# A change to a kernel

A Trainium2 kernel in raw Bass. Each change is traced through the code before it is run; then its result is given, and at the end why.

## The inputs

From the reference program:

~~~python
D_MODEL = 1024
BATCH = 1
SEQ = 256
DEPTH = 2
MEM_LEN = 256
RNN_WIDTH = D_MODEL
RNN_BLOCKS = 4
RNN_BLOCK = RNN_WIDTH // RNN_BLOCKS
CONV_WIDTH = 4
LRU_C = 8.0
HEAD_DIM = 64
N_Q_HEADS = D_MODEL // HEAD_DIM
N_KV_HEADS = 2
GROUP = N_Q_HEADS // N_KV_HEADS
ATTN_WIDTH = N_Q_HEADS * HEAD_DIM
KV_WIDTH = N_KV_HEADS * HEAD_DIM
WINDOW = 128
BLOCK = 128
ROPE_THETA = 500000.0
ROT_DIM = HEAD_DIM // 4
IN_COLS = 2 * RNN_WIDTH + ATTN_WIDTH + 2 * KV_WIDTH + 2 * D_MODEL
CROSS_HEADS = 4
CROSS_HEAD_DIM = D_MODEL // CROSS_HEADS
CROSS_WIDTH = CROSS_HEADS * CROSS_HEAD_DIM
D_FF = -(-8 * D_MODEL // (3 * 256)) * 256
LN_EPS = 1e-5
DEEPNORM_ALPHA = (2 * DEPTH) ** 0.25
DEEPNORM_BETA = (8 * DEPTH) ** -0.25
NEG_INF = -1e30
DEPTH_2 = 1
GRID_W = 64
CTX_LEN = 256
MIX_W = D_MODEL
NA_HEADS = 8
NA_HEAD_DIM = 64
NA_W = NA_HEADS * NA_HEAD_DIM
NA_KH = 8
NA_KW = 16
SGU_GROUPS = 8
SGU_W = MIX_W - NA_W
SGU_GROUP_DIM = SGU_W // SGU_GROUPS
SGU_CHUNK = 128
N_GROUPS = 4
def setup_inputs(seed=0):
    out = dict(first_inputs(seed))
    for name, value in second_inputs(seed + 1).items():
        if name != "x":
            out[name + "_2"] = value
    return out
def setup_inputs(seed=0):
    import zlib
    import numpy as np
    out = dict(_drawn_inputs(seed))
    spreads = {}
    factors = {'conv_b': 6.834,
     'b_rg': 42.13,
     'b_ig': 28.933,
     'sinks': 8.0,
     'q_gain_2': 8.0,
     'k_gain_2': 8.0,
     'rpb_2': 8.0,
     'sgu_ln_2': 200.0,
     'sgu_b_2': 200.0,
     'out_gain_2': 70.4,
     'rg_b_2': 200.0,
     're_b_2': 200.0,
     'rg_w_2': 5.676,
     're_w_2': 6.408,
     'w1_2': 4.788,
     'w3_2': 4.336,
     'w2_2': 4.396}
    for name, (base, spread) in spreads.items():
        noise = np.random.default_rng([zlib.crc32(name.encode()), seed]).standard_normal(out[name].shape)
        drawn = base * np.exp(spread * noise) if base else spread * noise
        out[name] = __import__('jax').numpy.asarray(drawn.astype(out[name].dtype))
    for name, factor in factors.items():
        out[name] = (out[name] * factor).astype(out[name].dtype)
    return out
~~~

## The kernel

This version passes the check below. Parts that the changes do not touch are left out, as marked.

~~~python
from contextlib import ExitStack, nullcontext
import numpy as np
import concourse.bass as bass
from concourse import mybir
F = mybir.dt.float32
R = mybir.dt.float32r
I32 = mybir.dt.int32
ALU = mybir.AluOpType
ACT = mybir.ActivationFunctionType
AX = mybir.AxisListType
S = 256
D = 1024
# ... lines 13 to 19 left out
NFAR = NEXP - 2
# ... lines 21 to 28 left out
def stream_plan(summed=None):
    plan = []
    def wide(name, l, col, rows=1024):
        for r in range(0, rows, 512):
            plan.append((name, l, r, 512, ((col, 512),)))
    def by_rows(name, l):
        for r in (0, 512):
            for c in (0, 512):
                plan.append((name, l, r, 512, ((c, 512),)))
    def mlp(a, a2, b, l, n, split, beside=()):
# ... lines 39 to 45 left out
        for c in range(n):
# ... lines 47 to 49 left out
            if split is None and c >= 2:
                per = -(-2 * len(beside) // 8)
                for i in range(per * (c - 2), min(per * (c - 1), 2 * len(beside))):
                    if summed is not None:
                        summed.add(len(plan))
                    plan.append(("w_ada_2", 0, 512 * (i % 2), 512, ((512 * beside[i // 2], 512),)))
        down(n - 1)
    for l in range(DEPTH):
        for c in range(6):
            wide("w_in", l, c * 512)
# ... lines 60 to 62 left out
        for c in range(4):
            wide("w_in", l, 3328 + c * 512)
        for c in range(2):
            wide("w_br_rnn", l, c * 512)
        for c in range(4):
            wide("ckv_w", l, c * 512)
        for c in range(2):
            wide("w_br_attn", l, c * 512)
        by_rows("w_out", l)
        for c in range(2):
            wide("cq_w", l, c * 512)
        by_rows("co_w", l)
        mlp("ffn_wi", "ffn_wi+", "ffn_wo", l, NFC, None, BY_DVE[l])
        if l == 0:
# ... lines 77 to 84 stand in the diff
class Tally:
    def __init__(self, sem, step=1):
        self.sem, self.step, self.n, self.at, self.way = sem, step, 0, {}, None
    def done(self, *key):
        self.n += self.step
        self.here(*key)
        self.here()
        return self.sem, self.step
    def here(self, *key):
        self.at[self.way, key] = self.n
    def value(self, key):
        return self.at.get((self.way, key), self.at.get((None, key)))
# ... lines 97 to 109 left out
    def wait_ge(self, tally, *key):
        value = tally.value(key)
        if value is None:
            assert isinstance(self.e, Dry), key
        elif self.seen.get(tally, 0) < value:
            self.seen[tally] = value
            self.e.wait_ge(tally.sem, value)
class Walk:
    def __init__(self, plan, summed):
# ... lines 119 to 129 left out
        self.slow = self.hold = self.loose = self.between = self.two = self.low_due = False
# ... lines 131 to 180 left out
    def feed(self, k):
        for _ in range(k):
            self.split_half()
# ... lines 184 to 196 left out
    def release(self, n):
        if n in self.split_no:
            self.gone.add(n)
            if not self.slow and not self.hold:
# ... lines 201 to 204 left out
    def tick(self):
# ... lines 206 to 210 left out
        if self.slow and not self.two or self.low_due:
# ... lines 212 to 221 left out
    def saved(self):
        return (dict(self.slot), list(self.slot_unit), set(self.gone), dict(self.until), dict(self.raw),
                list(self.raw_unit), set(self.freed), self.dma, self.split, self.taken, self.half, self.n,
                self.slow, self.hold, self.loose, self.two, self.low_due)
    def restore(self, kept):
        (self.slot, self.slot_unit, self.gone, self.until, self.raw, self.raw_unit, self.freed, self.dma, self.split,
         self.taken, self.half, self.n, self.slow, self.hold, self.loose, self.two, self.low_due) = (
            x.copy() if isinstance(x, (dict, list, set)) else x for x in kept)
    def gemm_rows(self, name, n_src, cols=512, by_src=False, units=None, keep=False, fine=False, mid=None, seq=None,
                  part=None, evac=None):
        per = 2048 // cols
        if units is None:
            units = [self.take(name) for _ in range(8 // per)]
        own = seq is not None
        if not own:
            us, srcs = range(len(units)), range(n_src)
            seq = [(u, i) for i in srcs for u in us] if by_src else [(u, i) for u in us for i in srcs]
        mid_at = 2 if own else len(seq) - 1
        for j, (u, i) in enumerate(seq):
            opens = all(o != i for _, o in seq[:j])
            closes = all(o != i for _, o in seq[j + 1:])
            for kk in range(per):
                if part:
                    part(units[u], u * per + kk, kk, per, i, opens and kk == 0, closes and kk == per - 1)
                if fine and kk == 1:
                    self.tick()
                if mid and kk == 1 and j == mid_at:
                    mid()
            if closes and evac:
                evac(i)
            if all(o != u for o, _ in seq[j + 1:]) and not keep:
                self.release(units[u])
            self.tick()
        return units
    def gemm_tiles(self, name, seq, half_of_unit, part=None, evac=None, at=None, fine=False):
        units, at = {}, at or {}
        half = [half_of_unit(u) for u, _ in seq]
        for j, (u, t) in enumerate(seq):
            if u not in units:
                units[u] = self.take(name)
            this = (half[j], t)
            opens = all((half[i], seq[i][1]) != this for i in range(j))
            closes = all((half[i], seq[i][1]) != this for i in range(j + 1, len(seq)))
            for kk in range(4):
                if part:
                    part(units[u], u, kk, t, opens and kk == 0, closes and kk == 3)
                if fine and kk == 1:
                    self.tick()
                if (j, kk) in at:
                    at[j, kk]()
            if closes and evac:
                evac(half[j], t)
            if all(v != u for v, _ in seq[j + 1:]):
                self.release(units[u])
            self.tick()
            if (j, 4) in at:
                at[j, 4]()
    def gemm_cols(self, name, part=None, evac=None):
        units = [self.take(name) for _ in range(2)]
        for u, n in enumerate(units):
            for ct in range(4):
                for kk in range(4):
                    if part:
                        part(n, u * 4 + kk, kk, ct)
                if u == 1 and ct % 2 == 1 and evac:
                    evac(ct // 2)
# ... lines 288 to 291 left out
    def cond_quarters(self, part=None):
        for u in range(2):
            n = self.take("w_ada_2")
            for kk in range(4):
                if part:
                    part(n, u, kk)
# ... lines 298 to 301 left out
    def mlp(self, nch, up, down, held, turn_hidden, up_part=None, hidden=None, down_part=None, lead=None):
# ... lines 303 to 307 left out
        def up_chunk(c):
            units = [self.take(up) for _ in range(2)]
            for u, t in ((0, 0), (0, 1), (1, 0), (1, 1)):
# ... lines 311 to 321 left out
                if t == 1:
                    if c == nch - 1 and held:
                        self.hold = True
# ... lines 325 to 375 left out
    def experts(self, pick=None, up_part=None, turn_hidden=None, hidden=None, down_part=None, scatter=None,
                combine=None, fetch=None, beside=()):
# ... lines 378 to 386 left out
        self.slow = True
# ... lines 388 to 393 left out
        for c in range(2 * NEXP):
# ... lines 395 to 405 left out
            if c in beside:
                beside[c]()
# ... lines 408 to 424 left out
def build(nc, ins, outs):
    ctx = ExitStack()
    with ctx:
        def sb(name, shape, dt=F, room=ctx):
            return room.enter_context(nc.sbuf_tensor(name, shape, dt))
# ... lines 430 to 435 left out
        PA = [sb(f"P0{k}", [128, 8, S], R) for k in "hl"]
        PB = [sb(f"P1{k}", [128, 8, S], R) for k in "hl"]
        memT = sb("memT", [128, 8, S])
        arena = sb("arena", [128, 6144])
# ... lines 440 to 443 left out
        vec_ = sb("vec", [128, 2 * NVEC + 66])
# ... lines 445 to 460 left out
        with ExitStack() as mid_room:
            mid = sb("mid", [128, 14336 - 10240], room=mid_room)
        with ExitStack() as mid_room:
            mid_pair = [sb(f"mid{k}", [128, 2048], R, mid_room) for k in "hl"]
# ... lines 465 to 479 left out
        mm = Tally(sem("s_sums_done"))
        act = Tally(sem("s_act_done"))
        vec = Tally(sem("s_vec_done"))
# ... lines 483 to 494 left out
        def arr(off, *shape, mid=mid):
# ... lines 496 to 498 left out
            home, o = next((x, o) for x, o in ((end, 14336), (mid, 10240), (tail, 6144), (arena, 0)) if off >= o)
# ... lines 500 to 565 left out
        bias = arr(A_GATE, 2, 8, 256, mid=mid2)
# ... lines 567 to 572 left out
        mo = [arr(512 * i, 512) for i in range(4)]
        xs_f, sq_y = arr(2560, 2, D), arr(5120, D)
        y_tmp = arr(A_GATE, 1024, mid=mid2)
# ... lines 576 to 579 left out
        rows = [flat(p[:, :, :]).rearrange("p (t d) -> p t d", t=2) for p in PA]
# ... lines 581 to 624 left out
            j = W.slot[n][0]
            return slots[j] if j < SPL else [p[:, :] for p in W.extra]
        def half_of(W, n, f):
            c = slice(f * 1024, (f + 1) * 1024)
            return [x[:, c] for x in slot_of(W, n)], raws[W.raw[n]][:, c]
        def flat_pair(pair):
# ... lines 631 to 636 stand in the diff
                    14: [("sc", 2)], 15: [("tp", 1)], 16: [("w", 1)], 17: [("tp", 2), ("tq", 3)], 18: [("w", 2), ("sc", 3)],
                    21: [("tp", 3)], 22: [("w", 3)]}
        LINKS_ACT = {7: [("tq", 0)], 9: [("ex", 0), ("nz", 0)], 11: [("tp", 0), ("tq", 1)], 12: [("o", 0)],
                     13: [("ex", 1), ("tq", 2), ("nz", 1)], 15: [("ex", 2), ("tp", 1), ("nz", 2)], 16: [("o", 1)],
                     17: [("tp", 2), ("tq", 3)], 18: [("o", 2)], 19: [("ex", 3)], 20: [("nz", 3)], 21: [("tp", 3)],
                     22: [("o", 3)]}
# ... lines 643 to 651 left out
        def fed(W, more, *when):
            at = {x: (lambda: W.feed(1)) for x in when}
            at.update(more)
            return at
        CQ_FED = ((0, 4), (1, 0), (2, 4), (3, 1), (3, 4), (4, 4), (5, 1), (5, 4), (6, 4), (7, 1), (7, 4))
# ... lines 657 to 659 left out
        def two_ways(waits, W, sparse, dense, emptied=None):
# ... lines 661 to 680 left out
        def mixer_pairs(l):
            return ((PA, PB), (PB, PA))[l]
        def block_pairs(l):
            return {0: (PB, PA), 1: (PA, PB), "d": (PB, PA)}[l]
        def tensor(e):
# ... lines 686 to 725 left out
            def to_columns(tag, src, waits, tb=(7, 6), n=8):
                turns(tag, src, lambda g: ((vec, "fm", *tag, g),), waits, tb, n)
            def to_affine(tag, src, waits, tb=(7, 6), n=8, off=0, early=False):
                turns(tag, src, lambda g: ((act if (g + off) % 2 == 0 or early else vec, "aff", *tag, g),), waits, tb, n)
            def rows_part(tag, x, ready, bank_of, by, cols=512):
                def part(n, k, kk, per, i, first, last):
                    b = bank_of(i)
                    unit_there(n, kk, per)
                    ready(i, k)
                    if first:
                        bank(b, *by(i))
                    m = mm3(banks[b][:, 0:cols], part_of(x, slice(None), k, slice(i * 128, (i + 1) * 128)),
                            part_of(view(n, per), slice(None), kk), first, last)
                    if kk == per - 1:
                        m.then_inc(*mm.done(*((*tag, i) if last else ())))
                        mm.here("unit", n)
                return part
            def cols_part(tag, x, ready, bank2, by):
                def part(n, k, kk, ct):
# ... lines 745 to 749 left out
                    m = mm3(banks[b][:, j * 256:j * 256 + 256],
                            part_of(view(n, 4), slice(None), kk, slice(ct * 128, (ct + 1) * 128)),
                            part_of(x, slice(None), k), k == 0 and j == 0, k == 7, skip=True)
# ... lines 753 to 755 left out
                return part
            def tiles_part(tag, x, ready, places, bank_of, by):
                def part(n, u, kk, t, opens, closes):
                    c, k = places[0](u), 4 * places[1](u) + kk
                    b = bank_of(c, t)
                    unit_there(n, kk, 4)
                    ready(t, k)
                    if opens:
                        bank(b, by(c, t))
                    m = mm3(banks[b][:, :], part_of(x, slice(None), k, slice(t * 128, (t + 1) * 128)),
                            part_of(view(n, 4), slice(None), kk), opens, closes)
                    if kk == 3:
                        m.then_inc(*mm.done(*((*tag, c, t) if closes else ())))
                        mm.here("unit", n)
                return part
            def columns_ready(tag):
                def ready(t, k):
                    pe.wait_ge(vec, "fm", *tag(t), k // 4)
                return ready
            def cond_part(l, which, b):
                def part(n, u, kk):
# ... lines 777 to 785 left out
                return part
            def norm_turn(l, which, b, b2, early):
# ... lines 788 to 795 left out
                W.hold = False
# ... lines 797 to 819 left out
            def mixer(l):
                x, y = ((PA, PB), (PB, PA))[l]
                mm.here("phase", l)
                def x_ready(t, k):
                    pe.wait_ge(vec, "fm", *(("n", 0, 3, t) if l else ("x", t)), k // 4)
# ... lines 825 to 833 left out
                for c in range(3):
                    if c == 2 and l == 0:
                        W.side.append(mem_columns())
                    W.gemm_rows("w_in", 2, 256 if c == 2 else 512,
                                part=rows_part(("qkv", l, c), x, x_ready, lambda t: t if c == 2 else 2 * c + t,
# ... lines 839 to 857 left out
                for c in range(4):
                    W.gemm_rows("w_in", 2, part=rows_part(("sg", l, c), x, x_ready, lambda t: 2 * (c % 2) + t,
# ... lines 860 to 864 left out
                W.slow = W.two = True
                for c in range(2):
                    W.gemm_rows("w_br_rnn", 2, part=rows_part(
# ... lines 868 to 875 left out
                for c in range(2):
                    W.gemm_rows("ckv_w", 2, part=rows_part(
# ... lines 878 to 881 left out
                W.slow = W.two = False
# ... lines 883 to 888 left out
                for c in range(2):
                    if c:
                        W.side.append(merged(0))
                    W.gemm_rows("w_br_attn", 2, part=rows_part(
# ... lines 893 to 897 left out
                def mg_ready(t, k):
                    pe.wait_ge(vec, "fm", "mg", l, k // 4, t, 0)
# ... lines 900 to 903 left out
                def hold():
                    W.hold = True
# ... lines 906 to 908 left out
                W.gemm_tiles("w_out", OUT_SEQ, OUT_AT[0], tiles_part(
                    ("res", l, 1), x, mg_ready, OUT_AT, lambda c, t: c + 2 * t, lambda c, t: (vec, "res", l, 1, t, c)),
                    at={(1, 4): room, (2, 4): hold, (6, 0): first_turn, (7, 4): lambda: W.feed(1)})
# ... lines 912 to 980 left out
            def cross(l):
                x, y = ((PB, PA), (PA, PB))[l]
                def q_ready(t, k):
                    pe.wait_ge(vec, "fm", "n", l, 1, t, k // 4)
# ... lines 985 to 1025 left out
                W.gemm_tiles("cq_w", IN_SEQ, IN_AT[0], tiles_part(
                    ("cq", l), x, q_ready, IN_AT, lambda c, t: 2 * c + t, lambda c, t: (act, "cq", l, 2 * c + t)),
                    at=fed(W, {(1, 2): second_turn}, *CQ_FED), fine=True)
# ... lines 1029 to 1038 left out
                W.gemm_tiles("co_w", OUT_SEQ, OUT_AT[0], tiles_part(
                    ("res", l, 2), y, o_ready, OUT_AT, lambda c, t: c + 2 * t, lambda c, t: (vec, "res", l, 2, t, c)),
                    at={(0, 1): lambda: W.feed(1), (2, 4): loose, (6, 0): first_turn, (7, 4): lambda: W.feed(1)}, fine=True)
                W.finish_side()
            def mlp(l, nch, up, down, x, y, ready, held):
                def second_turn():
                    norm_columns(l, 2, 1, True, (7, 0))
                def free():
                    W.hold = False
# ... lines 1048 to 1059 left out
                def up_part(c, n, u, t, behind=None):
                    b = 4 + (2 * c + t) % 3
                    for kk in range(4):
# ... lines 1063 to 1067 left out
                        m = mm3(banks[b][:, :], part_of(x, slice(None), k, slice(t * 128, (t + 1) * 128)),
                                part_of(view(n, 4), slice(None), kk), k == 0, k == 7)
# ... lines 1070 to 1074 left out
                def down_part(c, n, t):
                    p = c % 2
                    for hf in range(2):
                        b = 2 * hf + t
                        for k in range(2):
# ... lines 1080 to 1083 left out
                            m = mm3(banks[b][:, :], part_of(y, slice(None), 2 * p + k, slice(t * 128, (t + 1) * 128)),
                                    part_of(view(n, 2), slice(None), k, slice(hf * 512, (hf + 1) * 512)),
# ... lines 1086 to 1097 left out
            for l in range(DEPTH):
# ... lines 1099 to 1117 left out
                x, y = ((PB, PA), (PA, PB))[l]
                def mlp_ready(t, k):
                    pe.wait_ge(vec, "fm", "n", l, 2, t, k // 4)
# ... lines 1121 to 1124 left out
            W.open_slot(flat_pair(PB), first_of("w_out_2"))
# ... lines 1126 to 1144 left out
            def ctx_ready(t, k):
                pe.wait_ge(vec, "fm", "ctx", 1, 1, 0)
            ku = W.gemm_rows("w_in_2", 2, keep=True, evac=lambda t: heads(t), part=rows_part(
                ("k2", 0), cT, ctx_ready, lambda t: 4 + t, lambda t: ((vec, "nb", t),)))
            vu = W.gemm_rows("w_in_2", 2, keep=True, part=rows_part(
# ... lines 1150 to 1163 left out
            W.hold, W.pace = False, 1
            x2_ready = columns_ready(lambda t: ("x2", t))
            W.gemm_rows("w_in_2", 2, units=ku, evac=lambda t: heads(2 + t), part=rows_part(
                ("k2", 1), PA, x2_ready, lambda t: 2 + t, lambda t: ((vec, "nb", 2 + t),)))
            W.gemm_rows("w_in_2", 2, evac=lambda t: heads(4 + t), part=rows_part(
                ("q2",), PA, x2_ready, lambda t: t, lambda t: ((vec, "nb", 4 + t),)))
            mm.here("ph2")
            issued["ph2"] = W.dma
# ... lines 1172 to 1204 left out
                m.then_inc(*mm.done("gm", t))
            def cond_rows(i):
                c, b = (4, 5, 10, 11)[i], i % 2
                pe.wait_ge(vec, "sumc", c)
                bank(b, (vec, "rows", i))
                e.matmul(banks[b][:, :], allone[:, :], sums(c), start=True, stop=True).then_inc(*mm.done("rows", i))
# ... lines 1211 to 1217 stand in the diff
                    if i >= 5:
                        weigh2(i - 5)
                    if 3 <= i < n + 3:
                        turn2(i - 3)
                    if i < n and i % 2 == 0:
                        scores2(i)
                    for f, *at in beside.get(i, ()):
                        f(*at)
                    yield
            W.side.append(attention2())
            W.gemm_rows("w_in_2", 2, part=rows_part(("vs",), PA, x2_ready, lambda t: 2 + t, lambda t: ((act, "vs", t),)))
            W.gemm_rows("w_in_2", 2, units=vu, part=rows_part(
                ("v2", 1), PA, x2_ready, lambda t: t, lambda t: ((act, "v2", 1, t),)))
            W.gemm_rows("w_in_2", 2, fine=True, part=rows_part(
                ("u",), PA, x2_ready, lambda t: 2 + t, lambda t: ((act, "u", t),)))
            mm.here("x2_free")
            W.finish_side()
            mm.here("merge")
            W.raw_unit += [None] * 2
# ... lines 1237 to 1256 stand in the diff
            W.slow, W.hold = True, False
            W.feed(3)
            def router(t):
                o = slice(128 * t, 128 * t + 128)
                pe.wait_ge(vec, "fm", "f", t, 1)
                pe.wait_ge(vec, "rws")
                bank(t, (act, "lgT", t))
                for k in range(8):
                    m = mm3(banks[t][0:20, 0:128], [rwh[:, k, :], rwl[:, k, :]], part_of(PB, slice(None), k, o), k == 0, k == 7)
                m.then_inc(*mm.done("lgT", t))
            def turn_rows(t, bs):
                pe.wait_ge(vec, "fm", "f", t, 1)
# ... lines 1269 to 1303 left out
            def sparse():
                W.loose = True
                for k in range(8):
                    pe.wait_ge(vec, "at", 0)
# ... lines 1308 to 1313 left out
                for k in range(8):
                    pe.wait_ge(vec, "at", 1)
# ... lines 1316 to 1319 left out
                W.extra = flat_pair(PA)
                def up_part(c, n, u):
                    x, i, b = c // 2, c % 2, (4, 5, 0)[c % 3]
                    for kk in range(4):
# ... lines 1324 to 1328 left out
                        m = mm3(banks[b][:, :], part_of(x_of(x), slice(None), k), part_of(view(n, 4), slice(None), kk),
# ... lines 1330 to 1339 left out
                def down_part(c, n):
                    x, i = c // 2, c % 2
                    for hf in range(2):
                        b = ((6, 4) if x == NEXP - 1 else (3, 6) if x % 2 else (2, 1))[hf]
                        for k in range(2):
# ... lines 1345 to 1348 left out
                            m = mm3(banks[b][:, :], part_of(hid, slice(None), 2 * i + k),
                                    part_of(view(n, 2), slice(None), k, slice(hf * 512, (hf + 1) * 512)),
# ... lines 1351 to 1365 left out
                W.experts(up_part=up_part, turn_hidden=turn_hidden, down_part=down_part, scatter=scatter,
                          beside={2 * NFAR - 2: lambda: onehots_back(NFAR), 2 * NFAR: lambda: onehots_back(NFAR + 1)})
            def dense():
                mm.here("mlp", "d")
                def f_ready(t, k):
                    pe.wait_ge(vec, "fm", "f", t, k // 4)
                mlp("d", 2 * NEXP, "w1_2", "w2_2", PB, PA, f_ready, False)
            two_ways(pe, W, sparse, dense, emptied)
        def scalar(e):
# ... lines 1375 to 1395 left out
            def to_columns(tag, dst, t, waits, tb=(7, 6), n=8, k0=0, scale=1.0):
                for g in range(n // 4):
# ... lines 1398 to 1400 left out
                    put(dst[0][:, k:k + 4, t * 128:(t + 1) * 128], ps4(tb[g % len(tb)]), ACT.Copy, "fm", *tag, g, scale=scale)
            def to_affine(tag, dst, t, waits, scale, shift, tmp, tb=(7, 6), n=8, k0=0, off=0, early=False):
                for g in range(n // 4):
# ... lines 1404 to 1417 left out
                    put(dst[0][:, k:k + 4, t * 128:(t + 1) * 128], q, ACT.Copy, "fm", *tag, g)
                    tmp_by[i] = ("fm", *tag, g)
# ... lines 1420 to 1422 left out
            def norm_turn(l, which, b, dst, after, early):
# ... lines 1424 to 1435 left out
                W.hold = False
                W.pump()
                W.side.append(iter([None] * 2))
            def mixer(l):
# ... lines 1440 to 1466 left out
                for c in range(2):
                    W.gemm_cols("w_in", evac=lambda j: xr(c, j))
                for c in range(2):
                    W.gemm_cols("w_in", evac=lambda j: gr(c, j))
                for c in range(3):
                    if c == 2 and l == 0:
                        W.side.append(mem_columns())
                    W.gemm_rows("w_in", 2, 256 if c == 2 else 512, evac=lambda t: to_qkv(c, t))
# ... lines 1475 to 1483 left out
                def recurrence():
# ... lines 1485 to 1493 left out
                    for i in range(2):
                        s_ = slice(4 * i, 4 * i + 4)
                        ac.wait_ge(vec, *(("rnn_out", l, 0) if i else ("mult", l, 3)))
                        put(tn[:, s_, :], tn[:, s_, :], ACT.Sqrt, "sqrt", l, i)
# ... lines 1498 to 1502 left out
                        put(y[0][:, s_, :], xc[:, s_, :], ACT.Copy, "rnn", l, i)
# ... lines 1504 to 1552 left out
                def hold():
                    W.hold = True
# ... lines 1555 to 1557 left out
                W.gemm_tiles("w_out", OUT_SEQ, OUT_AT[0],
                             at={(1, 4): room, (2, 4): hold, (6, 0): first_turn, (7, 4): lambda: W.feed(1)})
            def attention(l, x, y, e0):
# ... lines 1561 to 1578 left out
                def scores(i):
                    t, h0, nh = groups[i]
                    s_, o = Sb[i % 3].rearrange("p (a b) -> p a b", a=nh), 16 * t + h0
                    ac.wait_ge(vec, "nm", l, i)
                    for j in range(nh):
                        put(s_[:, j, :], s_[:, j, :], ACT.Exp, "exp", l, i, bias=nm[:, o + 2 * j:o + 2 * j + 1],
# ... lines 1585 to 1606 left out
            def cross(l):
# ... lines 1608 to 1644 left out
                W.gemm_tiles("cq_w", IN_SEQ, IN_AT[0], evac=to_q, at=fed(W, {(1, 2): second_turn}, *CQ_FED), fine=True)
# ... lines 1646 to 1651 left out
                W.gemm_tiles("co_w", OUT_SEQ, OUT_AT[0], at={
                    (0, 1): lambda: W.feed(1), (2, 4): loose, (6, 0): first_turn, (7, 4): lambda: W.feed(1)}, fine=True)
                W.finish_side()
            def mlp(l, nch, up, down, held):
# ... lines 1656 to 1671 left out
                def free():
                    W.hold = False
# ... lines 1674 to 1681 left out
            for t in range(2):
                to_columns(("x", t), PA, t, [])
# ... lines 1684 to 1724 left out
            W.open_slot(flat_pair(PB), first_of("w_out_2"))
            W.extra_after = ("last_mlp",)
            ph = [(mm, "mlp_end", 1), (vec, "fm", "ctx", 1, 1, 0)]
# ... lines 1728 to 1755 left out
            ku = W.gemm_rows("w_in_2", 2, keep=True, evac=lambda t: heads(t, ("k2", 0, t), 4 + t))
            vu = W.gemm_rows("w_in_2", 2, keep=True, evac=lambda t: to_v(0, t))
            for t in range(2):
                to_affine(("x2", t), PA, t, ph, cols[:, 8:16], cols[:, 0:8], arr(5120, 1024), (5, 4))
            W.hold, W.pace = False, 1
            W.gemm_rows("w_in_2", 2, units=ku, evac=lambda t: heads(2 + t, ("k2", 1, t), 2 + t))
            W.gemm_rows("w_in_2", 2, evac=lambda t: heads(4 + t, ("q2", t), t))
            act.here("ph2")
            ph2 = at_all("ph2")
# ... lines 1765 to 1767 left out
            def turn2(i):
# ... lines 1769 to 1771 left out
                wait_for(ph2)
                put(PT2[i % 3], ps4(7), ACT.Copy, "pT2", i)
            square_before = [("hsq", 5)]
            def square(key, i, x, after):
                ac.wait_ge(vec, *after)
                ac.wait_ge(vec, "hsum", 5)
                wait_for(ph2)
# ... lines 1779 to 1781 left out
            def gelu_v():
# ... lines 1783 to 1785 left out
            def gate_u(t):
                ac.wait_ge(mm, "u", t)
                ac.wait_ge(vec, "rows", 0)
                ac.wait_ge(vec, "rows", 3)
                put(ub[:, t, :], banks[2 + t][:, :], ACT.Gelu_apprx_tanh, "u", t)
            def gate_out(t):
# ... lines 1792 to 1799 stand in the diff
                    if i >= 5 and items[i - 5][1] == 7:
                        t = items[i - 5][0]
                        square(("na", t), 4 + 2 * t, ona[:, t, :], ("na", t))
                    if 3 <= i < n + 3:
                        turn2(i - 3)
                    if i < n:
                        scores2(i)
                    for f, *at in beside.get(i, ()):
                        f(*at)
# ... lines 1809 to 1814 left out
            W.gemm_rows("w_in_2", 2, evac=to_vs)
            W.gemm_rows("w_in_2", 2, units=vu, evac=lambda t: to_v(1, t))
            W.gemm_rows("w_in_2", 2, fine=True)
            W.finish_side()
            act.here("merge")
            merge = at_all("merge")
            W.raw_unit += [None] * 2
            W.load()
            def f_columns(t, early):
# ... lines 1824 to 1836 stand in the diff
            def router(t):
                ac.wait_ge(mm, "lgT", t)
                wait_for(merge)
                put(lgT[:, 128 * t:128 * t + 128], banks[t][0:20, 0:128], ACT.Copy, "lgT", t)
            def turn_rows(t, bs):
                for i, b in enumerate(bs):
# ... lines 1843 to 1856 left out
            def sparse():
# ... lines 1858 to 1875 left out
                W.extra, W.extra_after = flat_pair(PA), ("all_rows",)
# ... lines 1877 to 1896 left out
                def down_part(c, n):
# ... lines 1898 to 1900 left out
                    for hf in range(2):
                        b = ((6, 4) if x == NEXP - 1 else (3, 6) if x % 2 else (2, 1))[hf]
                        o = slice(hf * 512, (hf + 1) * 512)
# ... lines 1904 to 1922 left out
                W.experts(pick, hidden=hidden, turn_hidden=turn_hidden, down_part=down_part, combine=combine,
                          beside={2 * NFAR - 2: lambda: onehots_back(NFAR), 2 * NFAR: lambda: onehots_back(NFAR + 1)})
# ... lines 1925 to 1928 left out
        def vector(e):
# ... lines 1930 to 1975 left out
            def to_columns(tag, dst, t, tb=(7, 6), n=8, k0=0, scale=None):
                for g in range(n // 4):
                    k, ps = k0 + 4 * g, ps4(tb[g % len(tb)])
                    hi, lo = (p[:, k:k + 4, t * 128:(t + 1) * 128] for p in dst)
                    ve.wait_ge(act, "fm", *tag, g)
                    if scale is None:
                        tt(lo, ps, f32(hi), ALU.subtract, "fm", *tag, g)
                    else:
                        stt(lo, ps, scale, f32(hi), ALU.mult, ALU.subtract, "fm", *tag, g)
            def to_affine(tag, dst, t, waits, scale, shift, tmp, tb=(7, 6), n=8, k0=0, off=0, early=False):
                lows = []
                for g in range(n // 4):
# ... lines 1988 to 1997 left out
                    def low_part(g=g, i=i, k=k, q=q):
                        hi, lo = (p[:, k:k + 4, t * 128:(t + 1) * 128] for p in dst)
                        ve.wait_ge(act, "fm", *tag, g)
                        tt(lo, q, f32(hi), ALU.subtract, "fm", *tag, g)
                        tmp_by[i] = ("fm", *tag, g)
# ... lines 2003 to 2020 left out
            def norm_turn(l, which, b2, dst, after, lows):
# ... lines 2022 to 2031 left out
                W.hold = False
# ... lines 2033 to 2087 left out
            def mixer(l):
# ... lines 2089 to 2119 left out
                for t in range(2):
                    x1, x2 = k3[:, t, :, 0:8], k3[:, t, :, 8:16]
                    c, s_ = (bcast_mid(rope[:, t, i, :], 18) for i in range(2))
# ... lines 2123 to 2140 left out
                def recurrence():
                    for i in range(4):
                        s_ = slice(2 * i, 2 * i + 2)
# ... lines 2144 to 2150 left out
                    for i in range(2):
                        s_ = slice(4 * i, 4 * i + 4)
# ... lines 2153 to 2219 left out
                def hold():
                    W.hold = True
# ... lines 2222 to 2224 left out
                W.gemm_tiles("w_out", OUT_SEQ, OUT_AT[0], evac=lambda c, t: ln_half(
                    l, 1, t, c, c + 2 * t, (lows[1], lambda: W.feed(1)) if t else None),
                    at={(1, 4): room, (2, 4): hold, (6, 0): first_turn, (6, 4): lambda: lows[0]()})
            def attention(l, x, y, e0):
# ... lines 2229 to 2240 left out
                def scores(i):
# ... lines 2242 to 2244 left out
                    ps, s_ = (x.rearrange("p (a b) -> p a b", a=nh) for x in (banks[b][:, :], Sb[i % 3]))
# ... lines 2246 to 2297 left out
            def cross(l):
# ... lines 2299 to 2307 left out
                def outs(i, t, hp):
                    s_ = slice(4 * hp, 4 * hp + 4)
                    ve.wait_ge(act, "o", l, i)
                    tt(y[1][:, s_, t * 128:(t + 1) * 128], ps4(7), f32(y[0][:, s_, t * 128:(t + 1) * 128]), ALU.subtract, "o", l, i)
                lows = []
                def second_turn():
                    lows.extend(norm_columns(l, 1, 1, x, (mm, "br_end", l), True))
# ... lines 2315 to 2317 left out
                W.gemm_tiles("cq_w", IN_SEQ, IN_AT[0], at=fed(W, {
# ... lines 2319 to 2325 left out
                W.gemm_tiles("co_w", OUT_SEQ, OUT_AT[0], evac=lambda c, t: ln_half(
                    l, 2, t, c, c + 2 * t, (lows[1], lambda: W.feed(1)) if t else None),
                    at={(0, 1): lambda: W.feed(1), (1, 4): lambda: norm_rows(l, 1, 1), (2, 4): loose,
                        (6, 0): first_turn, (6, 4): lambda: lows[0]()}, fine=True)
                W.finish_side()
            def mlp(l, nch, up, down, held, share_of=None):
# ... lines 2332 to 2343 left out
                def turn_hidden(c):
                    s_ = slice(2 * (c % 2), 2 * (c % 2) + 2)
                    ve.wait_ge(act, "hT", l, c)
                    tt(y[1][:, s_, :], ps2(7), f32(y[0][:, s_, :]), ALU.subtract, "hT", l, c)
# ... lines 2348 to 2350 left out
                def free():
                    W.hold = False
# ... lines 2353 to 2355 left out
            for t in range(2):
                to_columns(("x", t), PA, t)
# ... lines 2358 to 2418 left out
            W.open_slot(flat_pair(PB), first_of("w_out_2"))
            ph = [(mm, "mlp_end", 1), (vec, "fm", "ctx", 1, 1, 0)]
# ... lines 2421 to 2466 left out
            ku = W.gemm_rows("w_in_2", 2, keep=True, evac=lambda t: heads(t, 4 + t))
            vu = W.gemm_rows("w_in_2", 2, keep=True, evac=to_v)
# ... lines 2469 to 2473 left out
            for t in range(2):
                to_affine(("x2", t), PA, t, ph, cols[:, 8:16], cols[:, 0:8], arr(5120, 1024), (5, 4))
            W.hold, W.pace = False, 1
            W.gemm_rows("w_in_2", 2, units=ku, evac=lambda t: heads(2 + t, 2 + t))
            W.gemm_rows("w_in_2", 2, evac=lambda t: heads(4 + t, t))
            vec.here("ph2")
            ph2 = at_all("ph2")
            def scores2(i):
                t, hd = items[i]
                s_, b = S2[i % 4], 4 + i % 2
# ... lines 2484 to 2487 left out
                wait_for(ph2)
                stt(s_[:, 0:256], banks[b][:, 0:256], 0.125, bias[:, t, hd, :], ALU.mult, ALU.add)
                ts(s_[:, 256:512], banks[b][:, 256:512], 0.125, None, ALU.mult, None, "sc2", i)
                ve.wait_ge(vec, "sc2", i)
                red(mx2[:, i:i + 1], s_, ALU.max, "before")
# ... lines 2493 to 2531 left out
            def gate_out(t):
# ... lines 2533 to 2537 left out
            def cond_rows(i):
                o = gab[:, i // 2, (i % 2) * 512:(i % 2) * 512 + 512]
                ve.wait_ge(mm, "rows", i)
                ve.wait_ge(landed["gab0"])
                ve.wait_ge(landed["gab1"])
                tt(o, o, banks[i % 2][:, :], ALU.add, "rows", i)
            def y_columns(t, g, b, after, tmp=y_tmp):
# ... lines 2545 to 2552 stand in the diff
                for i in range(n + 5):
                    step[0] = i
                    for f, *at in late[i]:
                        f(*at)
                    if i >= 5:
# ... lines 2558 to 2561 left out
                    for f, *at in beside.get(i, ()):
                        f(*at)
# ... lines 2564 to 2569 left out
            for i in (len(items) + 5, len(items) + 6):
                for f, *at in late[i]:
                    f(*at)
            vec.here("merge")
            merge = at_all("merge")
            W.raw_unit += [None] * 2
            W.load()
            def f_columns(t, early):
                return to_affine(("f", t), PB, t, [(mm, "unit", W.slot_unit[SPL]), (vec, "cols", 1)], cols[:, 40:48],
# ... lines 2579 to 2585 stand in the diff
                tt(o, banks[2 * c + t][:, :], gab[:, 0, s_], ALU.mult, "mo", t, c)
                ve.wait_ge(vec, "mo", t, c)
                tt(h[:, t, s_], h[:, t, s_], o, ALU.add, "h2", t, c)
                ve.wait_ge(vec, "h2", t, c)
                e.bn_stats(ln_st(t)[:, c, :], h[:, t, s_]).then_inc(*vec.done("before"))
                if c:
                    o, v = 16 * t, smv(16 * t + 4, 1)
                    chain()
                    e.bn_aggr(smv(o, 2), flat(ln_st(t))).then_inc(*vec.done("before"))
                    chain()
                    stt(v, smv(o, 1), smv(o, 1), smv(o + 1, 1), ALU.mult, ALU.add, "before")
                    chain()
                    ts(v, v, EPS, None, ALU.add, None, "feps", t)
                    if t:
                        f_lows[0]()
                    ve.wait_ge(pool, "fpow", t)
# ... lines 2602 to 2614 stand in the diff
            for j in range(4):
                ts(count[:, j * 128:(j + 1) * 128], iota, float(128 * j + 1), None, ALU.add, None, "count")
            W.feed(2)
            ve.wait_ge(mm, "lg")
            ve.wait_ge(landed["rb0"])
            ve.wait_ge(landed["rb1"])
# ... lines 2621 to 2667 left out
            e.tensor_tensor_scan(ends, ones[:, 0:16], cnt, 0.0, ALU.mult, ALU.add).then_inc(*vec.done("before"))
# ... lines 2669 to 2681 left out
            for t in range(2):
                ts(Pall[:, t, :], count, first[:, t:t + 1], None, ALU.is_equal, None, "before")
                chain()
                stt(Pall[:, t, :], count, second[:, t:t + 1], f32(Pall[:, t, :]), ALU.is_equal, ALU.add, "at", t)
# ... lines 2686 to 2713 left out
            def sparse():
# ... lines 2715 to 2746 left out
                W.extra = flat_pair(PA)
# ... lines 2748 to 2764 left out
                def turn_hidden(c):
                    s_ = slice(2 * (c % 2), 2 * (c % 2) + 2)
                    ve.wait_ge(act, "ehT", c)
                    tt(hid[1][:, s_], halves(banks[7][:, 0:256]), f32(hid[0][:, s_]), ALU.subtract, "ehT", c)
                def down_part(c, n):
# ... lines 2770 to 2772 left out
                    for hf in range(2):
                        b = ((6, 4) if x == NEXP - 1 else (3, 6) if x % 2 else (2, 1))[hf]
                        o = slice(hf * 512, (hf + 1) * 512)
# ... lines 2776 to 2783 left out
                def places():
                    for i, at in enumerate((first, second)):
                        if i:
                            ve.wait_ge(vec, "idx", 1)
                        ts(smv(660, 2), at, -1.0, None, ALU.add, None, "before")
# ... lines 2789 to 2804 left out
                W.experts(pick, hidden=hidden, turn_hidden=turn_hidden, down_part=down_part, combine=combine,
                          beside={2 * NFAR - 6: places, 2 * NFAR - 4: lambda: onehot(NFAR), 2 * NFAR - 2: lambda: onehot(NFAR + 1)})
                for t in range(2):
                    for n in range(2):
                        s_, o = slice(n * 512, (n + 1) * 512), arr(512 * (2 * n + t), 512)
                        ve.wait_ge(mm, "eacc", NEXP - 1, t, n)
                        tt(o, banks[2 * n + t][:, :], gab[:, 1, s_], ALU.mult, "fin", t, n)
                        if n:
                            ve.wait_ge(vec, "fin", t, n)
                            ve.wait_ge(pool, "h", t)
                            tt(h[:, t, s_], h[:, t, s_], o, ALU.add, "out", t, n)
            def dense():
# ... lines 2817 to 2819 left out
                for t in range(2):
                    for n in range(2):
                        s_, o = slice(n * 512, (n + 1) * 512), arr(4096 + 512 * (2 * n + t), 512)
                        ve.wait_ge(mm, "acc", "d", t, n)
                        tt(o, banks[2 * n + t][:, :], gab[:, 1, s_], ALU.mult, "res", "d", 3, t, n)
                        if n:
                            ve.wait_ge(vec, "res", "d", 3, t, n)
                            tt(h[:, t, s_], h[:, t, s_], o, ALU.add, "dout", t, n)
            two_ways(ve, W, sparse, dense)
        def gpsimd(e):
# ... lines 2830 to 2841 left out
            for l in range(DEPTH):
                pool.here("phase", l)
                for i in range(4):
                    po.wait_ge(act, "w_ig", l, 7)
                    po.wait_ge(vec, "conv", l, 2 * i + 1)
                    s_ = slice(2 * i, 2 * i + 2)
                    e.tensor_tensor(gi[:, s_, :], gi[:, s_, :], xc[:, s_, :], ALU.mult).then_inc(*pool.done("gi", l, i))
# ... lines 2849 to 3088 left out
~~~

## The check

Each version is built for the chip and then run in the instruction-level simulator with its race detector on. The run must end, and the outputs must be finite and agree with the reference within bounds. A version can fail by a data race, a semaphore race, a deadlock, NaN or inf, wrong values, a read of memory that it has not written, or a refusal by the build. The simulator fills memory that was never written with NaN and refuses most reads of bytes that still belong to an earlier tile.

## Change 1, to the kernel above

~~~diff
--- before.py
+++ after.py
@@ -77,8 +77,7 @@
             wide("w_ada_2", 0, BY_PE * 512)
     for c in (1, 2, 0, 4, 3):
         wide("w_in_2", 0, c * 512)
-    for c in range(2):
-        wide("w_out_2", 0, c * 512)
+    by_rows("w_out_2", 0)
     mlp("w1_2", "w3_2", "w2_2", 0, 2 * NEXP, 2)
     return plan
 NVEC = 112
@@ -631,6 +630,7 @@
             return [flat(p[:, :, :]) for p in pair]
         def first_of(name, l=0):
             return next(n for n, u in enumerate(plan) if u[:2] == (name, l))
+        MIX_SEQ = ((0, 0), (1, 0), (2, 0), (0, 1), (1, 1), (3, 0), (2, 1), (3, 1))
         OUT_AT, IN_AT = (lambda u: u % 2, lambda u: u // 2), (lambda u: u // 2, lambda u: u % 2)
         quarters_of = [(t, hp) for hp in range(2) for t in range(2)]
         LINKS_PE = {7: [("tq", 0)], 8: [("sc", 0)], 11: [("tp", 0), ("tq", 1)], 12: [("w", 0), ("sc", 1)], 13: [("tq", 2)],
@@ -1211,7 +1211,7 @@
             def y_columns(t, g, b):
                 to_affine(("y2", t, g), (vb if g else ona)[:, t, :], ((vec, "rms", "sg" if g else "na", t),), (b,), 4, off=g)
             beside = {7: [(gate_mix, 0)], 8: [(gate_mix, 1)], 10: [(cond_rows, 1)], 11: [(cond_rows, 2)], 12: [(cond_rows, 3)],
-                      13: [(cond_rows, 0)], 18: [(y_columns, 0, 0, 4)], 20: [(y_columns, 0, 1, 2), (y_columns, 1, 1, 3)]}
+                      13: [(cond_rows, 0)], 18: [(y_columns, 0, 0, 4)]}
             def attention2():
                 n = len(items)
                 for i in range(n + 5):
@@ -1237,20 +1237,20 @@
             issued["merge"] = W.dma
             W.load()
             def y2_ready(t, k):
-                g = k // 4
-                pe.wait_ge(vec, "fm", "y2", t, g, 0)
+                pe.wait_ge(vec, "fm", "y2", t, k // 4, 0)
             def f_columns(t, early):
                 to_affine(("f", t), xs_f[:, t, :], ((vec, "fn", t),), early=early)
+            def gated():
+                y_columns(0, 1, 7)
+                y_columns(1, 1, 5)
+                y_columns(1, 0, 4)
+            def hold():
+                W.hold = True
             W.slow = False
             issued["cst"] = W.dma
-            W.gemm_rows("w_out_2", 2, seq=((0, 0), (1, 0), (1, 1), (0, 1)), mid=lambda: y_columns(1, 0, 5),
-                        part=rows_part(("mo", 0), PA, y2_ready, lambda t: t, lambda t: ((vec, "mo", t, 0),)))
-            W.slow = True
-            def merged2(t):
-                if t:
-                    W.slow, W.hold = False, True
-            W.gemm_rows("w_out_2", 2, by_src=True, mid=lambda: f_columns(0, True), evac=merged2,
-                        part=rows_part(("mo", 1), PA, y2_ready, lambda t: 2 + t, lambda t: ((vec, "mo", t, 1),)))
+            W.gemm_tiles("w_out_2", MIX_SEQ, OUT_AT[0], tiles_part(
+                ("mo",), PA, y2_ready, OUT_AT, lambda c, t: 2 * c + t, lambda c, t: (vec, "mo", t, c)),
+                at={(1, 4): gated, (4, 4): hold, (6, 4): lambda: W.feed(1), (7, 1): lambda: f_columns(0, True)})
             mm.here("y2_free")
             keep_up(4, 16)
             f_columns(1, False)
@@ -1792,8 +1792,14 @@
                 square(("sg", t), 5 + 2 * t, vb[:, t, :], ("go", t))
             def y_columns(t, g, b, after, tmp=y_tmp):
                 to_affine(("y2", t, g), PA, t, [(mm, "x2_free"), *at_all(after)], ogain, None, tmp, (b,), 4, 4 * g, g)
-            beside = {2: [(gelu_v,)], 16: [(gate_u, 0), (gate_u, 1)], 17: [(gate_out, 0), (gate_out, 1)],
-                      18: [(y_columns, 0, 0, 4, "ph2")], 20: [(y_columns, 0, 1, 2, "ph2"), (y_columns, 1, 1, 3, "ph2")]}
+            beside = {2: [(gelu_v,)], 18: [(y_columns, 0, 0, 4, "ph2"), (gate_u, 0), (gate_u, 1)],
+                      19: [(gate_out, 0), (gate_out, 1)]}
+            def gated():
+                y_columns(0, 1, 7, "merge", sq_y)
+                y_columns(1, 1, 5, "merge", sq_y)
+                y_columns(1, 0, 4, "merge", sq_y)
+            def hold():
+                W.hold = True
             def attention2():
                 n = len(items)
                 for i in range(n + 5):
@@ -1824,13 +1830,8 @@
                 to_affine(("f", t), PB, t, [(mm, "unit", W.slot_unit[SPL]), (vec, "cols", 1)], cols[:, 40:48], cols[:, 32:40],
                           arr(0, 1024), early=early)
             W.slow = False
-            W.gemm_rows("w_out_2", 2, seq=((0, 0), (1, 0), (1, 1), (0, 1)),
-                        mid=lambda: y_columns(1, 0, 5, "merge", sq_y))
-            W.slow = True
-            def merged2(t):
-                if t:
-                    W.slow, W.hold = False, True
-            W.gemm_rows("w_out_2", 2, by_src=True, mid=lambda: f_columns(0, True), evac=merged2)
+            W.gemm_tiles("w_out_2", MIX_SEQ, OUT_AT[0], at={
+                (1, 4): gated, (4, 4): hold, (6, 4): lambda: W.feed(1), (7, 1): lambda: f_columns(0, True)})
             f_columns(1, False)
             W.slow, W.hold = True, False
             W.feed(2)
@@ -2545,8 +2546,13 @@
                 to_affine(("y2", t, g), PA, t, [(mm, "x2_free"), *at_all(after)], ogain, None, tmp, (b,), 4, 4 * g, g)
             beside = {3: [(gate_stats, 0)], 4: [(gate_norm, 0), (gate_stats, 1)], 5: [(gate_norm, 1)], 8: [(gate_add, 0)],
                       9: [(gate_add, 1)], 10: [(cond_rows, 1)], 11: [(cond_rows, 2)], 12: [(cond_rows, 3)], 13: [(cond_rows, 0)],
-                      17: [(gate_out, 0), (gate_out, 1)], 18: [(y_columns, 0, 0, 4, "ph2")],
-                      20: [(y_columns, 0, 1, 2, "ph2"), (y_columns, 1, 1, 3, "ph2")]}
+                      18: [(y_columns, 0, 0, 4, "ph2"), (gate_out, 0), (gate_out, 1)]}
+            def gated():
+                y_columns(0, 1, 7, "merge", sq_y)
+                y_columns(1, 1, 5, "merge", sq_y)
+                y_columns(1, 0, 4, "merge", sq_y)
+            def hold():
+                W.hold = True
             late, step = [[] for _ in range(len(items) + 7)], [0]
             def attention2():
                 n = len(items)
@@ -2579,7 +2585,7 @@
                                  cols[:, 32:40], arr(0, 1024), early=early)
             f_lows = []
             def merged2(c, t):
-                s_, o = slice(c * 512, (c + 1) * 512), mo[2 * c + t]
+                s_, o = slice(c * 512, (c + 1) * 512), mo[3 if t else 2 * c]
                 ve.wait_ge(mm, "mo", c, t)
                 ve.wait_ge(vec, "rows", 0)
                 wait_for(merge)
@@ -2602,13 +2608,9 @@
                     ts(xs_f[:, t, :], h[:, t, :], smv(o + 5, 1), None, ALU.mult, None, "fn", t)
                     if t:
                         f_lows[1]()
-                        W.slow, W.hold = False, True
             W.slow = False
-            W.gemm_rows("w_out_2", 2, seq=((0, 0), (1, 0), (1, 1), (0, 1)), mid=lambda: y_columns(1, 0, 5, "merge", sq_y),
-                        evac=lambda t: merged2(0, t))
-            W.slow = True
-            W.gemm_rows("w_out_2", 2, by_src=True, mid=lambda: f_lows.extend(f_columns(0, True)),
-                        evac=lambda t: merged2(1, t))
+            W.gemm_tiles("w_out_2", MIX_SEQ, OUT_AT[0], evac=merged2, at={
+                (1, 4): gated, (4, 4): hold, (6, 4): lambda: W.feed(1), (7, 1): lambda: f_lows.extend(f_columns(0, True))})
             f_columns(1, False)
             W.slow, W.hold = True, False
             ve.wait_ge(landed["cst"])
~~~

### Trace

1. Hunks in order.
 - Plan: `w_out_2` goes from two `wide` columns to `by_rows`, four units either way.
 - `MIX_SEQ` is added.
 - PE: `beside` loses its step-20 entry. `gated` transposes y2(0,1), (1,1), (1,0) into banks 7, 5, 4. Two `gemm_rows` become one `gemm_tiles` over banks 0 to 3.
 - ACT: `gate_u` moves 16→18, behind `y_columns`; `gate_out` moves 17→19. The same `gated`, `hold` and `gemm_tiles` appear.
 - DVE: `gate_out` moves 17→18; the same `gated` appears; `mo[2 * c + t]` becomes `mo[3 if t else 2 * c]`; `W.slow, W.hold` leaves `merged2`; the `gemm_tiles` call has `evac=merged2`.

2. Plan against indices. `by_rows` appends (r0,c0), (r0,c1), (r512,c0), (r512,c1), so unit u has column u%2 and row block u//2. `OUT_AT` is exactly `u % 2`, `u // 2`, and `k = 4 * places[1](u) + kk`. Each unit is still 512 rows by 512 columns, read as `view(n, 4)`. `first_of("w_out_2")` names the same index and the plan length is unchanged. Weights and contraction rows agree.

3. `MIX_SEQ` by hand, as (c,t):
 - j0 (0,0) k0–3, opens.
 - j1 (1,0), opens.
 - j2 (0,0) k4–7, closes.
 - j3 (0,1), opens.
 - j4 (1,1), opens.
 - j5 unit 3, (1,0), closes.
 - j6 (0,1), closes.
 - j7 (1,1), closes.

 Every pair gets k 0–7 once, with one start and one stop. Banks 2c+t are 0, 2, 1, 3, one per group, so no group's first matmul clears another's written bits. The Trainium skill's PSUM page makes that clearing a per-bank matter, and here banks are not shared.

4. Names. `tiles_part` with tag `("mo",)` signals `mm.done("mo", c, t)`; `merged2` waits `(mm, "mo", c, t)`. `gemm_tiles` calls `evac(half[j], t)`, which is `merged2(c, t)`. The bank release is `(vec, "mo", t, c)`, and `tt(... "mo", t, c)` makes it. `bank(b, by(c, t))` takes a single tuple, and the new lambda gives one. All match.

5. Can PE stop on y2? j0 and j1 need y2(0,0), produced at side step 18. `gated` runs at (1,4), before j2 needs y2(0,1) and j3 needs y2(1,0). Its PE waits are `rms` of sg 0, sg 1 and na 1; DVE emits those in its side steps or in late slots 21 and 22, ahead of its own `gated`. No wait points forward.

6. Late list: could `gate_out` at 18 push past the end? The list has 16+7=23 entries. Its body is left out. The na square of t=1 comes at step 20 and must fit in 21 and 22, so a chain of the same kind from 18 would end near 20. Nothing printed shows an overrun.

7. ACT step 18 now has `y_columns`, waiting `(mm, "x2_free")`, ahead of `gate_u`. Does anything before `x2_free` on PE need act "u"? Banks 2 and 3 passed to y2 at the old step 20, and that entry is gone; they now pass to "mo", after `x2_free`. The three gemms have 4, 4 and (with `fine`) 8 ticks; if a tick is one side step, steps 0–15 lie before `x2_free`. PE's step 18 transpose needs na 0 and the release of bank 4. Then ACT goes y2(0,0), `gate_u`, then `gate_out` at 19; DVE goes y2(0,0) low part, then `gate_out`, which feeds ACT's square. Both engines meet in that order, with no cycle.

8. `sq_y` as scratch for three turns. With off=1, (0,1) and (1,1) are scaled by DVE; with off=0, (1,0) is scaled by ACT. `q2T` uses these words earlier. The list passed is `at_all("merge")`, and PE records `merge` after `finish_side`, hence after its last read of `q2T`. The second odd turn overwrites the first's half: DVE's low part waits `(act, "fm", ...)`, so ACT's read is done, and `tmp_by[i]` records DVE's own read. Whether a load after merge lands in that half is left out.

9. `vb` is now read by PE after `merge`, where before it was read at step 20. Could something overwrite it? `merged2` writes `mo` only after mm "mo" of j2, and all `gated` transposes precede j2 in PE order; the tensor engine page says matmuls complete in program order. The two added raw buffers are loaded after merge; their address and that of `vb` are left out. `ona` was already read at that time by y_columns(1,0). This remains the riskiest read.

10. `mo` mapping: (0,0)→mo[0], (1,0)→mo[2], both t=1 →mo[3]. `f_columns(0, True)` uses `arr(0,1024)`, which is mo[0] and mo[1]. With the new order (0,1) is merged after t=0 and could meet that scratch, but mo[3] is words 1536–2047, clear of it. mo[0]'s read precedes "fn",0 in DVE, with `ve.wait_ge(vec, "h2", t, c)` after it; PE waits "fn" and ACT waits PE. Reuse of mo[3] by (1,1) follows the wait on "h2",1,0. Ordered.

11. `f_lows`: filled at (7,1), inside the kk loop. `f_lows[0]()` is called in merged2(1,1), after kk=3 of j7. Two entries exist for n=8. `bn_aggr` runs under `if c:`, after c=0 of the same t (j2 before j5, j6 before j7). Fine. PE at (7,1) waits "fn",0, emitted at j5 and depending on pool "fpow",0 only.

12. Banks for the turns: 7 then f_columns on 7 and 6; 5 and 4 come from scores and y2(0,0). Every one goes through a tracked release, so no engine reads a bank that PE writes.

13. Walk state: all three engines have `hold` at (4,4), `feed(1)` at (6,4) and f_columns at (7,1), with `W.slow` False throughout. Units 0, 1 and 2 are live together until j3, three at once as in the `w_out` order. Units 0 and 1 release before hold, in the same way on each engine. The body of `split_half`, which `feed` calls, is left out; the call sites agree. PB is guarded by `(mm, "unit", W.slot_unit[SPL])`.

14. Weighing: order, names, banks and scratch all close. What stays open is the address of `vb` against loads issued at merge, and one more `feed`. The riskiest new access is PE's late read of `vb`; its order against `mo` is closed by `gated` at (1,4). A pass is forecast.

Verdict before the run: it passes the check (chance of passing: 75 in 100).

### Result

The version passed the check.

## Why change 1 passed

A near version failed with a data race:

~~~text
RaceCondition: Single-core race (core 0)
WRITE(arena) without proper synchronization with prior op READ(arena) which is DVE instruction #1232, but this WRITE is only synchronized with DVE instructions through #1230.
Prior Instruction I-6574 : DVE TensorTensor wait:S[s_vec_done]>=873 out=[dt.float32@h_set+1024:[[2048, 128], [1, 512]]] in=[dt.float32@h_set+1024:[[2048, 128], [1, 512]], dt.float32@arena_set+512:[[6144, 128], [1, 512]]] op=AluOpType.add  update:S[s_vec_done]++1
[cut]
~~~

From that version to this one:

~~~diff
--- before.py
+++ after.py
@@ -1796,6 +1796,6 @@
                       19: [(gate_out, 0), (gate_out, 1)]}
             def gated():
-                y_columns(0, 1, 7, "ph2")
-                y_columns(1, 1, 5, "ph2")
+                y_columns(0, 1, 7, "merge", sq_y)
+                y_columns(1, 1, 5, "merge", sq_y)
                 y_columns(1, 0, 4, "merge", sq_y)
             def hold():
@@ -2549,6 +2549,6 @@
                       18: [(y_columns, 0, 0, 4, "ph2"), (gate_out, 0), (gate_out, 1)]}
             def gated():
-                y_columns(0, 1, 7, "ph2")
-                y_columns(1, 1, 5, "ph2")
+                y_columns(0, 1, 7, "merge", sq_y)
+                y_columns(1, 1, 5, "merge", sq_y)
                 y_columns(1, 0, 4, "merge", sq_y)
             def hold():
@@ -2586,5 +2586,5 @@
             f_lows = []
             def merged2(c, t):
-                s_, o = slice(c * 512, (c + 1) * 512), mo[2 * c + t]
+                s_, o = slice(c * 512, (c + 1) * 512), mo[3 if t else 2 * c]
                 ve.wait_ge(mm, "mo", c, t)
                 ve.wait_ge(vec, "rows", 0)
~~~

The easiest place to break is the `mo` scratch. `mo` is four 512-word pieces from arena word 0, and `f_columns` uses `arr(0, 1024)` as scratch, which is `mo[0]` and `mo[1]`. Apart from the waits for their banks, its PE transposes for t=0 wait only on `(vec, "fn", 0)`, so no printed line orders the scratch writes after what DVE does later.

Before the change both c=0 merges came ahead of c=1, t=0, so the add for (0,1) preceded "fn", 0. `MIX_SEQ` closes (1,0) at j5, which emits "fn", 0, and (0,1) only at j6; `f_columns(0, True)` starts at (7,1). With `mo[2 * c + t]`, (0,1) sits in `mo[1]`.

The message fits. DVE #1232 is an add into `h_set+1024`, which is t=1, c=0, reading `arena_set+512`, which is `mo[1]`; the write is ordered only through #1230, likely the "fn", 0 instruction. The part of the message shown does not name the writer; likely it is the scaling write of `f_columns(0, True)`.

`mo[3 if t else 2 * c]` puts t=1 in words 1536 to 2047, outside the scratch. Its second use follows `ve.wait_ge(vec, "h2", t, c)` of (0,1). The t=0 pieces are read before "fn", 0. The rule comes from the code and the message.

On a chip. No chip run of this version is shown, and a pass in the simulator leaves that open.

The trace in hindsight. Step 10 decided it: "(0,1) is merged after t=0 and could meet that scratch, but mo[3] is words 1536–2047, clear of it" is the hazard that the near run shows.

Step 14 ranked the read of `vb` as riskiest, while the near run failed on `mo`.

Step 6 (the end of the `gate_out` chain), the half of `sq_y` used in step 8, the address of `vb` in step 9 and the comparison with the `w_out` order in step 13, whose `OUT_SEQ` is not printed, rested on left-out lines. The pass settles for the checker the doubts of steps 6, 8, 9 and 13. Changing the `mo` index alone, with the older `y_tmp` scratch, was not run.

To carry over. When a reordered matmul sequence lets one row tile finish before another, recheck every scratch shared with the next stage: a signal that used to follow all earlier reads may now be issued before some of them.
